# A change to a kernel

A Trainium2 kernel in raw Bass. Each change is traced through the code before it is run; then its result is given, and at the end why.

## The inputs

From the reference program:

~~~python
D_MODEL = 1024
BATCH = 1
SEQ = 128
DEPTH = 2
DEC_BATCH = 1
DEC_SEQ = 256
PAST_LEN = 128
GRID_W = 64
N_HEADS = 8
N_KV_HEADS = 4
HEAD_DIM = 64
KV_GROUP = N_HEADS // N_KV_HEADS
ROPE_THETA = 10000.0
Q_BLOCK = 128
ATTN_Q_W = N_HEADS * HEAD_DIM
ATTN_KV_W = N_KV_HEADS * HEAD_DIM
GMLP_GROUPS = 4
GMLP_CHUNK = 128
GMLP_GROUP_W = 128
GMLP_W = GMLP_GROUPS * GMLP_GROUP_W
DN_HEADS = 4
DN_DK = 128
DN_DV = 128
DN_W = DN_HEADS * DN_DV
DN_CHUNK = 64
CONV_K = 5
N_DIR = 2
N_BRANCH = 3
BRANCH_W = 512
IN_SIZES = (ATTN_Q_W, ATTN_KV_W, ATTN_KV_W, GMLP_W, GMLP_W, 3 * DN_W, N_DIR * DN_HEADS, N_DIR * DN_HEADS, DN_W, N_BRANCH * D_MODEL)
IN_W = sum(IN_SIZES)
FFN_DIM = 2816
N_EXPERTS = 8
TOP_K = 2
EXPERT_DIM = 1408
N_MOD = 6
EPS = 1e-6
kernel_name = 'hybrid_diffusion_prefix_trunk_step'
~~~

The reference program's inputs, by name, type and shape:

~~~text
x_prompt: float32 [1, 128, 1024]
x_sample: float32 [1, 256, 1024]
cache_attn_k: float32 [1, 2, 128, 4, 64]
cache_attn_v: float32 [1, 2, 128, 4, 64]
state_delta: float32 [1, 2, 2, 4, 128, 128]
c: float32 [1, 1024]
c_ctx: float32 [1024]
ada_w: float32 [2, 1024, 6144]
ada_b: float32 [2, 6144]
norms: float32 [2, 4, 1024]
w_in: float32 [2, 1024, 7184]
qk_norm: float32 [2, 2, 64]
gmlp_norm: float32 [2, 512]
gmlp_ws: float32 [2, 4, 128, 128]
gmlp_bs: float32 [2, 4, 128]
dn_conv: float32 [2, 5, 1536]
dn_a_log: float32 [2, 2, 4]
dn_dt_bias: float32 [2, 2, 4]
dn_norm: float32 [2, 128]
w_branch: float32 [2, 3, 512, 1024]
w_out: float32 [2, 1024, 1024]
ffn_w_gate: float32 [1, 1024, 2816]
ffn_w_up: float32 [1, 1024, 2816]
ffn_w_down: float32 [1, 2816, 1024]
moe_router: float32 [1, 1024, 8]
moe_w_gate: float32 [1, 8, 1024, 1408]
moe_w_up: float32 [1, 8, 1024, 1408]
moe_w_down: float32 [1, 8, 1408, 1024]
~~~

## The kernel

This version passes the check below. Parts that the changes do not touch are left out, as marked.

~~~python
import math
from contextlib import ExitStack
import numpy as np
import concourse.bass as bass
from concourse import mybir
F32 = mybir.dt.float32
F32R = mybir.dt.float32r
BF16 = mybir.dt.bfloat16
U32 = mybir.dt.uint32
I32 = mybir.dt.int32
ALU = mybir.AluOpType
ACT = mybir.ActivationFunctionType
AX = mybir.AxisListType
P = 128
D = 1024
KT = D // P
DEPTH = 2
CTX, LAT = 128, 256
TOK = CTX + LAT
NT = TOK // P
# ... lines 21 to 41 left out
    at = [expert_at(item, side) for item, side in BY_RANK]
# ... lines 43 to 64 left out
ADA_AT = (dict(p=(4, 5, 6), d0=(7,), d1=(), oc=(8, 9), wo=(10, 11), nb=(12, 13), n4=(14, 15)),
          dict(p=(16, 17), d0=(18,), d1=(), oc=(19, 20), wo=(21,), nb=(22, 23), n4=()))
P_AT = (4, 7, 10)
ADA_U = 12
ADA_M, ADA_G = 32, 4
ADA_SETS = [ADA_FIRST] + [at[spot] for at in ADA_AT for spot in ("p", "d0", "d1", "oc", "wo", "nb", "n4") if at[spot]]
# ... lines 71 to 78 stand in the diff
           at_s=12, at_m=12, at_e=12, at_t=12, at_pt=12, at_pv=12, at_n=3, at_ot=3, at_o=3,
           b_mm=3, b_v=3, b_t=3, b_ev=3,
           d_x=9, d_d0=6, d_e=12, d_pool=6, d_m=6, d_mt=3, d_t1=6, d_ct=30, d_w=15, d_we=30,
           d_tt=12, d_uu=15, d_tu=27, d_uvk=6, d_uwe=6, d_kd=6,
           s_ws=12, s_vn=6, s_z=6, s_st=6, s_o=6, s_or=6,
           oc_sq=2, oc_v=4, oc_mm=3, oc_ev=3, gsig=4,
           br_mm=24, br_ev=8, wo_mm=1, o_up=18, o_lo=18,
# ... lines 86 to 88 left out
def constants():
# ... lines 90 to 104 left out
    parts.append((np.arange(P)[:, None] % ADA_M == np.arange(ADA_W)[None, :]))
# ... lines 106 to 114 left out
        by_rows.append(-1.0 * np.where(half0, low, up))
    parts.append(by_rows[0])
    e = np.arange(NE)
    parts += [i <= j, np.tile(np.arange(P) + 1.0, (P, 1)), np.tile((e[None] < e[:, None]).reshape(1, -1), (P, 1)),
              np.tile(np.arange(NI), (P, 1)), np.tile(rank_tables().reshape(1, -1), (P, 1))]
# ... lines 120 to 126 stand in the diff
          gmlp_norm, gmlp_ws, gmlp_bs, dn_conv, dn_a_log, dn_dt_bias, dn_norm, w_branch, w_out, ffn_g, ffn_u, ffn_d,
          router, moe_g, moe_u, moe_d, xpark, y_prompt, y_sample, new_k, new_v, new_s):
    ctx = ExitStack()
    with ctx:
        def sb(name, n, dt=F32):
# ... lines 132 to 142 left out
        H = sb_at("hT", KT * TOK)
        GT = sb_at("gates", 24 * TOK)
        CV = sb_at("conv", 12 * COUT)
        KK_ = sb("ktok", NT * 512)
        OT = sb_at("oT", 12 * TOK)
        RX = sb_at("work", 10240)
# ... lines 149 to 151 left out
        modv = sb("modv", DEPTH * 96)
        sm = sb("small", SMALL)
        def v3(ap, a):
            return ap.rearrange("p (a b) -> p a b", a=a)
        hT, xt = v3(H[:, :], KT), v3(RX[:, 0:NT * D], NT)
        steps = [CV[:, 0:D]] * NT, [H[:, D * t:D * (t + 1)] for t in range(NT)]
        junk = RX[:, 5120:6144]
        gain_rows = v3(RX[:, 3072:5120], 2), v3(OT[:, 2304:4352], 2)
# ... lines 160 to 169 left out
        eps1, eps128, one1 = (cst[:, 770 + i:771 + i] for i in range(3))
        iota8 = cst[:, 773:773 + NE]
        ada_sel = cst[:, 773 + NE:773 + NE + ADA_W]
        c_eye = 773 + NE + ADA_W
# ... lines 174 to 177 left out
        HQ = [slice(32 * g, 32 * (g + 1)) for g in range(DNH)]
        nrmT = rows[:, 0:64].rearrange("p (l a k) -> p l a k", l=DEPTH, a=4)
        adab = rows[:, 64:160].rearrange("p (l m) -> p l m", l=DEPTH)
        bsT = rows[:, 176:184].rearrange("p (l g) -> p l g", l=DEPTH)
        cwT = rows[:, 184:304].rearrange("p (l j n) -> p l j n", l=DEPTH, j=CONV_K)
        mod = modv[:, :].rearrange("p (l a k s) -> p l a k s", l=DEPTH, a=6, k=KT)
# ... lines 184 to 209 left out
        CH = slice(0, CHUNK), slice(CHUNK, P)
        def lane_bank(b, x, half=0):
# ... lines 212 to 239 left out
        ada_buf = RX[:, 6144:7168]
# ... lines 241 to 261 left out
        xslots, yslots = (nc.dram_tensor(n, (NI * SLOTS, D), F32, kind="Internal").ap() for n in ("xslots", "yslots"))
# ... lines 263 to 265 left out
        ytok, xs = gt(D), gt(D)
# ... lines 267 to 270 left out
        before, item = v3(route[:, 2 * P:2 * P + NE * NE], NE), route[:, 2 * P + NE * NE:2 * P + NE * NE + NI]
# ... lines 272 to 292 left out
        side_xs = RX[:, 3072:3072 + D]
# ... lines 294 to 296 left out
        yrow = h2tok, v3(ring[:, 0:NT * D], NT)
        grow, gjunk = v3(ring[:, SLOT:SLOT + 2 * D], 2), ring[:, 2 * SLOT:2 * SLOT + D]
# ... lines 299 to 301 left out
        def small(n):
            off[0] += n
            assert off[0] <= SMALL
            return sm[:, off[0] - n:off[0]]
        ba = v3(small(48), NT)
        beta, gg, t1, t2, beg, edec, eg = (v3(small(24), NT) for _ in range(7))
        gcs = v3(small(24), NT)
        table = small(NI + 2).bitcast(I32)
        gm = small(48).rearrange("p (t c n) -> p t c n", t=NT, c=2)
        egl = small(48).rearrange("p (t c n) -> p t c n", t=NT, c=2)
        expa, dtb = small(8), small(8)
# ... lines 313 to 319 stand in the diff
        baw = OT[:, 4224:4352]
        baT = KK_[0:16, 1024:1024 + TOK]
        dngain = sb("dngain", DK)
        diag = v3(sb("diag", TOK)[:, :], NT)
        rtw = sb("routerw", KT * NE + ADA_M - NE)
# ... lines 325 to 329 left out
        S = {n: sem(n) for n in PER}
        (cst_in, mask_in, rows_in, x_in, bf_ok, rt_mm, rt_ev, side_out, sc_ok, ada_mm, ada_ev, ada_t, ada_cp, mod_ok, lw_in, cache_in, parked,
         unparked, kv_out, st_out, st_in, y_out, gu_g, gu_u, gu_s, gu_f, gu_hi, gu_h, w_hi, w_lo, down_mm, rl_mm, rl_e, ht_mm, ht_ev, route_in,
         ots_full, mw_hi, mv_lo, th_mm, hh_ok, hl_ok, ga_lo, mg_mm, msg_ok, mh_ok, ga_mm, ga_ev, dn_mm, yt_ok,
         route_ok, s_zero, zero_out, rows0, rows1, rows2, xs_in, ys_out, y_a, y_s, xo_ev, sp_turn, act_step, dve_step, pool_step) = (sem(n) for n in (
            "cst_in mask_in rows_in x_in bf_ok rt_mm rt_ev side_out sc_ok ada_mm ada_ev ada_t ada_cp mod_ok lw_in cache_in parked "
            "unparked kv_out st_out st_in y_out gu_g gu_u gu_s gu_f gu_hi gu_h w_hi w_lo down_mm rl_mm rl_e ht_mm ht_ev route_in "
# ... lines 337 to 341 left out
        def y_of(t):
            return banks[:, 512 * Y_BANK[t]:512 * Y_BANK[t] + D]
# ... lines 344 to 360 left out
        def side_pieces(b):
            n = side_cols(b, 1)
            return [(slice(0, P), slice(0, n))] + ([(CH[0], slice(n, 256))] if n < 256 else [])
# ... lines 364 to 384 left out
        def wait(eng, name, layer, n):
            if PER[name] * layer + n > 0:
                eng.wait_ge(S[name], PER[name] * layer + n)
        def linker(eng, step):
            n = [0]
            def link(ins):
                n[0] += 1
                ins.then_inc(step, 1)
                eng.wait_ge(step, n[0])
# ... lines 394 to 396 left out
        FF_GU, FF_DN = 11, 6
        order = [("ada", n) for n in ADA_FIRST]
        for layer, at in enumerate(ADA_AT):
            for ada, first, last in (("", 0, 2), (0, 2, 3), (1, 3, 4), (2, 4, 7), ("d0", 7, 9), ("d1", 9, 14), ("oc", 14, 18), ("wo", 18, 20), ("nb", 0, 0)):
                order += [("ada", n) for n in (at["p"][ada:ada + 1] if ada in (0, 1, 2) else at[ada] if ada else ())]
                order += [(kind, layer, i) for i in range(first, last) for kind in (("w", "w_hi") if 7 <= i < 14 else ("w",))]
            if layer == 0:
                order += [(kind, i) for i in range(FF_GU + FF_DN) for kind in ("ff", "ff_hi")]
            order += [("ada", n) for n in at["n4"]]
# ... lines 406 to 416 left out
        def wblock(layer, i, m, split=False):
            s0 = slot(at_ring("w", layer, i)) * SLOT
            return v3((ringS if split else ring)[:, s0:s0 + SLOT], KT)[:, :, P * m:P * (m + 1)]
        def raw_unit(layer, i, split=False):
# ... lines 421 to 448 left out
        def freed(eng, unit):
# ... lines 450 to 454 left out
            elif kind in ("w", "w_hi"):
# ... lines 456 to 460 left out
                else:
                    wait(eng, *(("wo_mm", layer, 1) if i == 18 else ("y_mm", layer, NT)))
            elif at[0] < FF_GU:
                eng.wait_ge(gu_u, 2 * (at[0] + 1))
            elif at[0] < FF_GU + FF_DN - 1:
                eng.wait_ge(down_mm, at[0] - FF_GU + 1)
            else:
                wait(eng, "y_mm", 0, 2 * NT)
# ... lines 469 to 474 left out
        def ff_parts(j):
            u = at_ring("ff", j)
            r0, h0 = slot(u) * SLOT, slot(u + 1) * SLOT
            n, parts = (KT * 256, 2) if j < FF_GU else (len(ff_rows(j - FF_GU)) * D, 1)
# ... lines 479 to 582 left out
        def _(sp):
# ... lines 584 to 586 left out
            sp.dma_start(xt[:, 0], x_prompt[0]).then_inc(x_in, 16)
            sp.dma_start(xt[:, 1:3], x_sample[0].rearrange("(t p) n -> p t n", p=P)).then_inc(x_in, 16)
            for u, (kind, *at) in enumerate(order):
                if u == 1:
                    sp.wait_ge(rows_in, 96)
                if kind == "w" and at[1] == 4:
                    wait(sp, "xt_p", at[0], KT)
                    sp.dma_start(xpark.rearrange("p (t n) -> p t n", t=NT), xt).then_inc(parked, 16)
# ... lines 595 to 601 left out
                if kind == "w" and at[1] == 9:
                    sp.wait_ge(s_zero, at[0] + 1)
                    sp.dma_start((xslots, yslots)[at[0]].rearrange("(i p) n -> p i n", p=P),
                                 RX[:, 6144:7168].unsqueeze(1).to_broadcast([P, NI, D])).then_inc(zero_out, 16)
# ... lines 606 to 628 left out
                else:
                    ks = ff_rows(at[0] - FF_GU)
                    load(u, wslot(u, len(ks), D), ffn_d[0, P * ks.start:P * ks.stop].rearrange("(k p) n -> p k n", p=P))
            def moe_load(e, j, v):
                ex = slice(0, 1) if e is None else bass.ds(e, 1)
                g, k, n = m_shape(j)
                r = slice(P * m_first(j), P * (m_first(j) + k))
# ... lines 636 to 644 left out
            def slot_rows(x, i):
                one = slice(i, i + 1) if isinstance(i, int) else bass.ds(i, 1)
# ... lines 647 to 671 left out
            wait(sp, "y_mm", 1, NT)
# ... lines 673 to 717 left out
        def _(pool):
# ... lines 719 to 731 left out
            for layer in range(DEPTH):
                wait(pool, "xk", layer, 0)
# ... lines 734 to 770 left out
                for pair in range(3):
                    if pair:
                        wait(pool, "s_or", layer, 2 * pair)
                    for d in range(2):
                        t = TILE[pair][d]
                        h4 = slice(4 * d, 4 * d + 4)
# ... lines 777 to 804 left out
                pool.dma_start(xt, xpark.rearrange("p (t n) -> p t n", t=NT)).then_inc(unparked, 16)
# ... lines 806 to 809 left out
            pool.wait_ge(zero_out, 16 * DEPTH)
# ... lines 811 to 831 left out
            pool.wait_ge(unparked, 16 * DEPTH)
            pool.wait_ge(kv_out, 32 * DEPTH)
            pool.wait_ge(st_out, 32 * DEPTH)
        @block.tensor
        def _(pe):
# ... lines 837 to 846 left out
            def ada_quad(n, half, b):
# ... lines 848 to 853 left out
                for j in range(ADA_G):
                    k = ADA_G * half + j
                    last = mm(B[b][ADA_M * j:ADA_M * (j + 1), :], scP[:, k, ADA_W - 2 - 2 * c:ADA_W - 2 - 2 * c + ADA_M],
# ... lines 857 to 859 left out
            def ada_turn(units, b, buf):
                w = 2 * len(units)
                pe.wait_ge(ada_ev, set_end(units))
                for m in range(4):
                    last = mm(B[b][:, w * m:w * (m + 1)], buf[:, m * P:(m + 1) * P], ada_sel[:, 0:w], start=True, stop=True)
                last.then_inc(ada_t, 1)
            def ada_quads(units, b):
                for n in units:
                    for half in range(2):
                        ada_quad(n, half, b)
            def turn_x(layer, idx, between=None, ks=range(KT)):
                for k in ks:
                    if k == 4 and between:
                        between()
                    if k >= 4:
                        wait(pe, "h_d" if k % 2 else "h_a", layer, 4 * idx + (k - 4) // 2 + 1)
                    for t in range(NT):
                        if k == 0:
                            wait(pe, "x_dg", layer, NT * idx + t + 1)
                        last = mm(B[T_BANK[k % 4]][:, t * P:(t + 1) * P], xt[:, t, k * P:(k + 1) * P], diag[:, t], start=True, stop=True)
                    last.then_inc(S["xt_p"], 1)
            def gain_row(layer, a, g, half, b):
# ... lines 882 to 884 left out
                last.then_inc(S["gr_mm"], 1)
# ... lines 886 to 901 left out
            def token_tiles(layer, n, i, between=None):
                for g in range(2):
# ... lines 904 to 911 left out
                    for t in range(NT):
# ... lines 913 to 919 left out
                        ts = slice(t * P, (t + 1) * P)
# ... lines 921 to 928 left out
                    if g == 0 and between:
                        between()
            for layer in range(DEPTH):
                at = ADA_AT[layer]
                def unit(i):
                    return at_ring("w", layer, i)
                if layer == 0:
                    pe.wait_ge(sc_ok, 1)
                    turn_x(layer, 0, ks=range(4))
                    ada_quads(ADA_FIRST, 0)
                    ada_turn(ADA_FIRST, 0, KK_)
# ... lines 940 to 946 stand in the diff
                        if n == P_AT[q]:
                            for half in range(2):
                                ada_quad(u, half, 2)
                        elif n == P_AT[q] + 1 and u == at["p"][-1]:
                            ada_turn(at["p"], 2, KK_)
# ... lines 952 to 1034 left out
                def scores(i):
# ... lines 1036 to 1038 left out
                    for b in range(2):
                        r = slice(64 * b, 64 * b + 64)
# ... lines 1041 to 1104 left out
                for pair in range(3):
# ... lines 1106 to 1127 left out
                    if dn_ada:
                        ada_turn(dn_ada, 0, dn_rows)
# ... lines 1130 to 1204 left out
                ada_quads(at["oc"], 6)
# ... lines 1206 to 1210 left out
                ada_turn(at["oc"], 6, KK_)
                wait(pe, "oc_ev", layer, 3)
                for m in range(8):
# ... lines 1214 to 1219 left out
                    i, cs = 14 + m // 2, slice((m % 2) * P, (m % 2 + 1) * P)
                    raw, low = raw_unit(layer, i), raw_unit(layer, i, True)
                    for b in range(3):
# ... lines 1223 to 1227 left out
                        for k in range(4):
                            q = 4 * b + k
                            if i == 14:
                                last = mm(out, raw[:, q, cs], oT[:, b, k], start=k == 0, stop=k == 3)
                            else:
                                high = wb_hi[(i - 15) % 2]
                                mm(out, high[:, q, cs], o_hi[:, q], start=k == 0, stop=False)
                                mm(out, high[:, q, cs], o_lo[:, q], start=False, stop=False)
                                last = mm(out, low[:, q, cs], o_hi[:, q], start=False, stop=k == 3)
                        last.then_inc(S["br_mm"], 1)
                ada_quads(at["wo"], 0)
# ... lines 1239 to 1242 left out
                ada_turn(at["wo"], 0, ada_buf)
                wait(pe, "o_lo", layer, O_LO.index("me7") + 1)
                for t in range(NT):
                    if t == NT - 1:
                        pe.wait_ge(ada_cp, set_end(at["wo"]))
                    for half in range(2):
                        out, ts, low = y_of(t)[:, 512 * half:512 * (half + 1)], slice(t * P, (t + 1) * P), raw_unit(layer, 18 + half, True)
# ... lines 1250 to 1259 left out
                        if half:
                            last.then_inc(S["y_mm"], 1)
                        elif t == NT - 1:
                            last.then_inc(S["wo_mm"], 1)
                    if t == 0:
                        for half in range(2):
                            wait(pe, "gr_ev", layer, half + 1)
                            gain_row(layer, 2, 1, half, 2 + half)
                wait(pe, "gr_ev", layer, 4)
                wait(pe, "xk", layer, 2)
                ada_quads(at["nb"], 7)
                turn_x(layer, 1)
                ada_turn(at["nb"], 7, ada_buf)
# ... lines 1273 to 1296 left out
                if layer == 0:
                    gate_up(0)
                    pe.wait_ge(mod_ok, 4)
                    pe.wait_ge(ada_cp, set_end(at["nb"]))
# ... lines 1301 to 1307 left out
                    wait(pe, "gr_ev", layer, 8)
                    for u in range(FF_DN):
# ... lines 1310 to 1314 left out
                        for t in range(NT):
                            if u == 0 and t == NT - 1:
                                pe.wait_ge(gu_h, FG)
                            ts = slice(t * P, (t + 1) * P)
                            for half in range(2):
                                out, cs = y_of(t)[:, 512 * half:512 * (half + 1)], slice(512 * half, 512 * (half + 1))
                                for k in ks:
# ... lines 1322 to 1327 stand in the diff
                            last.then_inc(down_mm, 1)
                else:
                    for k in range(KT):
                        wait(pe, "h_d" if k % 2 else "h_a", layer, 4 + k // 2 + 1)
                        last = mm(B[6][ADA_M * (k % 4):ADA_M * (k % 4 + 1), 0:TOK], rtw[:, NE * k:NE * k + ADA_M], hT[:, k], start=k < 4, stop=k >= 4)
# ... lines 1333 to 1343 left out
                    for n in range(1, 2 * NT):
                        if n == 2 * NT - 1:
                            pe.wait_ge(ada_cp, set_end(at["nb"]))
# ... lines 1347 to 1396 left out
                    def side_turn(s, b):
                        pe.wait_ge(side_g, gated(s, b))
                        for m in range(2):
                            part = CH[0] if P * m >= side_cols(b, 1) else slice(0, P)
# ... lines 1401 to 1492 left out
                            pair_visit(item_v, v)
                        elif item_v is not None:
                            main_visit(item_v, v)
                    pe.wait_ge(route_ok, 5)
                    n_items = pe.value_load(table[0:1, NI:NI + 1], min_val=N_FIX, max_val=MAX_ITEMS)
# ... lines 1498 to 1505 stand in the diff
        @block.scalar
        def _(act):
            go = nc.scalar.activation
            link = linker(act, act_step)
            def copy(out, in_):
                return go(out, in_, ACT.Copy)
            act.wait_ge(rt_ev, 5)
            go(scP[:, :, ADA_W - 2:ADA_W], rows[:, 160:176].rearrange("p (s k) -> p k s", s=2), ACT.Silu).then_inc(sc_ok, 1)
            def y_root(layer, idx, t):
# ... lines 1515 to 1520 stand in the diff
                link(go(junk, xt[:, t], ACT.Square, accum_out=xss[:, t:t + 1]))
                go(xss[:, t:t + 1], xss[:, t:t + 1], ACT.Sqrt, bias=eps1, scale=1.0 / D).then_inc(S["x_rt"], 1)
            def row_copies(layer, idx, qs, bank):
                for q in qs:
                    wait(act, "gr_mm", layer, 4 * idx + q + 1)
                    copy(gain_rows[idx][:, q // 2, 512 * (q % 2):512 * (q % 2 + 1)], B[bank[q]][:, :]).then_inc(S["gr_ev"], 1)
            def h_upper(layer, idx, split=True, between=None):
                act.wait_ge(mod_ok, 4 * layer + 2 * idx + 1)
                for k in range(0, KT, 2):
                    if k == 2 and between:
                        between()
                    wait(act, "xt_p", layer, KT * idx + k + 1)
                    for s, lo, hi in SEG:
                        last = go(hT[:, k, lo:hi], B[T_BANK[k % 4]][:, lo:hi], ACT.Identity, bias=mod[:, layer, 3 * idx, k, s:s + 1],
                                  scale=mod[:, layer, 3 * idx + 1, k, s:s + 1])
                    last.then_inc(S["h_a"], 1)
                    if split:
                        for i, made in enumerate(("h_a", "h_d")):
                            wait(act, made, layer, 4 * idx + k // 2 + 1)
                            copy(hT_hi[:, k + i], hT[:, k + i]).then_inc(S["h_hi"], 1)
# ... lines 1541 to 1553 left out
            def ff_upper(j, it=None, only=slice(0, 2)):
# ... lines 1555 to 1559 left out
            def ada_copy(units, b, buf):
                act.wait_ge(ada_mm, units[-1] + 1)
                copy(buf[:, 0:512], B[b][:, :]).then_inc(ada_ev, 1)
            for layer in range(DEPTH):
                at = ADA_AT[layer]
# ... lines 1565 to 1568 left out
                if layer == 0:
                    act.wait_ge(x_in, 32)
                    for t in range(NT):
                        x_root(layer, 0, t)
                    ada_copy(ADA_FIRST, 0, KK_)
                if layer == 0:
                    h_upper(layer, 0, between=lambda: upper_w(0, 0, 0))
                    act.wait_ge(bf_ok, 1)
                else:
                    upper_w(layer, 0, 0)
                    h_upper(layer, 0)
                    act.wait_ge(ada_cp, set_end(ADA_AT[0]["n4"]))
# ... lines 1581 to 1585 left out
                for j in range(12):
# ... lines 1587 to 1590 left out
                    if j == P_AT[len(at["p"]) - 1]:
                        ada_copy(at["p"], 2, KK_)
# ... lines 1593 to 1610 left out
                go(GT[:, 12 * CROW:12 * CROW + 8 * COUT], CV[:, 0:8 * COUT], ACT.Square).then_inc(S["dsq"], 1)
# ... lines 1612 to 1614 left out
                go(dsq[:, 0], B[2][:, 0:COUT], ACT.Sqrt, bias=eps128, scale=float(DK))
                go(dsq[:, 1], B[3][:, 0:COUT], ACT.Sqrt, bias=eps1).then_inc(S["droot"], 1)
# ... lines 1617 to 1623 left out
                go(asq, qkv[:, :, 0:768], ACT.Square).then_inc(S["a_sq"], 1)
# ... lines 1625 to 1628 left out
                link(go(t2, t2, ACT.Exp, scale=-1.0))
                go(expa, expa, ACT.Exp)
                go(t2, t2, ACT.Ln, bias=one1).then_inc(S["ba_l"], 1)
                wait(act, "a_ss", layer, 1)
                go(ass, ass, ACT.Sqrt, bias=eps1, scale=1.0 / HD).then_inc(S["a_rt"], 1)
# ... lines 1634 to 1643 left out
                for t in range(NT):
                    link(go(gsc, vB[:, t], ACT.Square, accum_out=vss[:, t:t + 1]))
                go(vss, vss, ACT.Sqrt, bias=eps1, scale=1.0 / 512).then_inc(S["v_rt"], 1)
# ... lines 1647 to 1655 left out
                for i in range(6):
                    wait(act, "tr_mm", layer, i + 1)
                    if i < 3:
                        go(qTt[:, :, i * P:(i + 1) * P], v3(B[2 + i][:, :], 4), ACT.Copy, scale=HD ** -0.5).then_inc(S["tr_ev"], 1)
# ... lines 1660 to 1667 left out
                for i in range(n_at + 4):
                    if i < n_at:
# ... lines 1670 to 1676 left out
                        for b in range(2):
                            h = 8 * t + 4 * (j // 2) + 2 * b + j % 2
                            last = go(Pb[:, i % 2, b, 0:w], B[2 + 2 * (i % 2) + b][:, 0:w], ACT.Exp, bias=anm[:, 2 * i + b:2 * i + b + 1],
                                      accum_out=ars[:, h:h + 1])
# ... lines 1681 to 1700 left out
                for pair in range(3):
                    gates_of(pair, "head")
                    if pair < 2 and at[("d0", "d1")[pair]]:
                        ada_copy(at[("d0", "d1")[pair]], 0, dn_rows)
# ... lines 1705 to 1723 left out
                go(RX[:, 0:1536], OT[:, 3072:4608], ACT.Square).then_inc(S["oc_sq"], 1)
                wait(act, "oc_v", layer, 1)
                go(oss, oss, ACT.Sqrt, bias=eps1, scale=1.0 / DK).then_inc(S["oc_sq"], 1)
                for t in range(NT):
                    evac(T_Z + t, zs[:, t], ACT.Silu)
                ada_copy(at["oc"], 6, KK_)
# ... lines 1730 to 1768 left out
                ada_copy(at["wo"], 0, ada_buf)
                split_out("w18b")
                split_out("w19a")
                split_out("w19b")
                row_copies(layer, 0, range(4), (2, 3, 2, 3))
                y_root(layer, 0, 0)
# ... lines 1775 to 1785 stand in the diff
                        act.wait_ge(gu_h, idx - 1)
                    go(sgb[:, r], B[r][:, 0:TOK], ACT.Silu).then_inc(gu_s, 1)
                if layer == 0:
                    def unit(j, it=None):
# ... lines 1790 to 1796 stand in the diff
                    with act.Fori(0, 2) as it:
                        for j in range(1, 1 + FF_LOOP):
                            unit(j, it)
                    for j in range(1 + 2 * FF_LOOP, FF_GU):
# ... lines 1801 to 1815 stand in the diff
                    m_upper(act, 1, 0, 0)
                    act.wait_ge(ht_mm, 2 * NT)
                    for n in range(2 * NT):
                        copy(h2tok[:, n // 2, 512 * (n % 2):512 * (n % 2 + 1)], B[H_BANK[n]][:, :]).then_inc(ht_ev, 1)
                    m_upper(act, 1, 1, 0)
                    act.wait_ge(route_ok, 2)
# ... lines 1822 to 1846 left out
                    def side_silu(s, b):
                        act.wait_ge(side_mm, side_done(s, 2 * b + 1))
                        for ps, cs in side_pieces(b):
                            last = go(side_sg[s % 2][ps, cs], side_bank(s)[ps, cs], ACT.Silu)
# ... lines 1851 to 1948 left out
            link(go(vss, vss, ACT.Sqrt, bias=eps1, scale=0.0))
            for q, b in enumerate((0, 1, 5, 7)):
                wait(act, "gr_mm", DEPTH - 1, 4 + q + 1)
                copy(grow[:, q // 2, 512 * (q % 2):512 * (q % 2 + 1)], B[b][:, :]).then_inc(S["gr_ev"], 1)
            def scaled(t):
                act.wait_ge(moved[t], 64)
                go(yrow[0][:, t], yrow[0][:, t], ACT.Copy, scale=m8[:, 8 * t:8 * t + 1]).then_inc(y_a, 1)
            def sum_root(t):
                act.wait_ge(y_s, t + 1)
                link(go(gjunk, yrow[0][:, t], ACT.Square, accum_out=vss[:, t:t + 1]))
                go(vss[:, t:t + 1], vss[:, t:t + 1], ACT.Sqrt, bias=eps1, scale=1.0 / D).then_inc(S["y_rt"], 1)
# ... lines 1960 to 1966 left out
        def _(dve):
# ... lines 1968 to 1982 left out
            def ada_take(units, b):
                n_u = len(units)
                layer, i0 = divmod(units[0], ADA_U)
                dve.wait_ge(ada_t, set_end(units))
                dst = mod[:, layer].rearrange("p a k s -> p (a k) s")[:, 4 * i0:4 * (i0 + n_u)].rearrange("p (u m) s -> p u m s", u=n_u)
                bias = adab[:, layer, 4 * i0:4 * (i0 + n_u)].rearrange("p (u m) -> p u m", u=n_u).unsqueeze(3).to_broadcast([P, n_u, 4, 2])
                v.tensor_tensor(dst, B[b][:, 0:8 * n_u].rearrange("p (m u s) -> p u m s", m=4, u=n_u), bias, ALU.add).then_inc(ada_cp, 1)
                for i in [i0 + u for u in range(n_u) if i0 + u in ADA_DONE]:
                    dve.wait_ge(ada_cp, set_end(units))
                    a, g = ADA_DONE[i]
                    m = mod[:, layer, a]
                    if a in (1, 4):
# ... lines 1995 to 2004 stand in the diff
                v.tensor_scalar(diag[:, t], ident, xss[:, t:t + 1], None, ALU.mult).then_inc(S["x_dg"], 1)
            def h_lower(layer, idx, split=True, between=None):
                def lower_h(k):
                    wait(dve, "h_hi", layer, KT * idx + k + 1)
                    v.tensor_tensor(hT_lo[:, k], hT[:, k], hT_hi[:, k].bitcast(F32), ALU.subtract).then_inc(S["h_v"], 1)
                dve.wait_ge(mod_ok, 4 * layer + 2 * idx + 1)
                for k in range(1, KT, 2):
                    wait(dve, "xt_p", layer, KT * idx + k + 1)
                    for s, lo, hi in SEG:
                        last = v.tensor_scalar(hT[:, k, lo:hi], B[T_BANK[k % 4]][:, lo:hi], mod[:, layer, 3 * idx + 1, k, s:s + 1],
                                               mod[:, layer, 3 * idx, k, s:s + 1], ALU.mult, ALU.add)
                    last.then_inc(S["h_d"], 1)
                    if split:
                        if k > 1:
                            lower_h(k - 2)
                        lower_h(k - 1)
                    if k == 1 and between:
                        between()
                if split:
                    lower_h(KT - 1)
            for layer in range(DEPTH):
                at = ADA_AT[layer]
# ... lines 2027 to 2030 left out
                if layer == 0:
                    dve.wait_ge(cst_in, 16)
                    for t in range(NT):
                        x_diag(layer, 0, t)
                    dve.wait_ge(mask_in, 16)
                    v.tensor_copy(lmask[:, :], RX[:, 6144:6144 + NMASK]).then_inc(bf_ok, 1)
                    ada_take(ADA_FIRST, 0)
                if layer == 0:
                    h_lower(layer, 0, between=lambda: lower_block(0, 0))
                else:
                    lower_block(0, 0)
                    h_lower(layer, 0)
# ... lines 2043 to 2045 left out
                for j in range(12):
# ... lines 2047 to 2049 left out
                    for k in range(1, CONV_K):
                        ins = v.scalar_tensor_tensor(cv[:, j], pre[:, j, k:k + COUT], w[:, k:k + 1], cv[:, j], ALU.mult, ALU.add)
# ... lines 2052 to 2054 left out
                    if j - 1 == P_AT[len(at["p"]) - 1]:
                        ada_take(at["p"], 2)
# ... lines 2057 to 2064 left out
                v.reciprocal(dsq[:, 0:2], dsq[:, 0:2]).then_inc(S["qkn"], 1)
# ... lines 2066 to 2072 left out
                note(v.tensor_tensor(t1, ba[:, :, 8:16], dtb.unsqueeze(1).to_broadcast([P, NT, 8]), ALU.add), "ba_v", layer, 1)
                wait(dve, "a_sq", layer, 1)
                v.tensor_reduce(ass, asq.rearrange("p t (h d) -> p (t h) d", d=HD), AX.X, ALU.add).then_inc(S["a_ss"], 1)
                wait(dve, "ba_l", layer, 1)
                link(v.scalar_tensor_tensor(gg, t1, 0.0, t2, ALU.max, ALU.add))
# ... lines 2078 to 2081 left out
                link(v.reciprocal(ass, ass))
# ... lines 2083 to 2091 left out
                for t in (1, 2):
# ... lines 2093 to 2099 left out
                    last = v.tensor_tensor(x2, rt[2], rt[3], ALU.add)
# ... lines 2101 to 2111 left out
                link(v.reciprocal(vss, vss))
# ... lines 2113 to 2117 left out
                for t in range(NT):
                    wait(dve, "b_mm", layer, t + 1)
                    for g in range(4):
                        gs = slice(g * P, (g + 1) * P)
                        last = v.scalar_tensor_tensor(uB[:, t, gs], B[2 + t][:, gs], bsT[:, layer, g:g + 1], uB[:, t, gs],
                                                      ALU.add, ALU.mult)
                    last.then_inc(S["b_v"], 1)
                n_at = 4 * NT
                for i in range(n_at + 3):
# ... lines 2127 to 2132 left out
                    if i >= 6 and i % 4 == 2:
# ... lines 2134 to 2136 left out
                        link(v.reciprocal(rinv, rinv))
# ... lines 2138 to 2142 left out
                for pair in range(3):
# ... lines 2144 to 2153 left out
                    if pair < 2 and at[("d0", "d1")[pair]]:
                        ada_take(at[("d0", "d1")[pair]], 0)
# ... lines 2156 to 2168 left out
                    for d in range(2):
                        last = v.tensor_tensor(D_U[d], D_U[d], eye, ALU.add)
# ... lines 2171 to 2174 left out
                    for c in range(2):
                        last = v.tensor_tensor(D_T[c], D_T[c], eye, ALU.add)
# ... lines 2177 to 2179 left out
                    for s in range(1, LAST + 1):
                        wait(dve, "d_uu", layer, 5 * pair + s)
                        for d in range(2):
                            last = v.tensor_tensor(D_U[d], D_U[d], lane_bank(4, d), ALU.add)
                        note(last, "d_tu", layer, 9 * pair + 2 * s - 1)
                        if s < LAST:
                            wait(dve, "d_tt", layer, 4 * pair + s)
                            for c in range(2):
                                last = v.tensor_tensor(D_T[c], D_T[c], lane_bank(3, c), ALU.add)
                            note(last, "d_tu", layer, 9 * pair + 2 * s)
                        lower_gates(splits_by(pair, f"u{s}"))
                    for step in range(2):
# ... lines 2192 to 2207 left out
                        for d in range(2):
                            last = v.tensor_tensor(state[:, d], state[:, d], v3(B[4 + 3 * d][:, :], 4), ALU.add)
# ... lines 2210 to 2213 left out
                    for d in range(2):
# ... lines 2215 to 2217 left out
                        else:
                            ins = v.tensor_tensor(osum[:, t], B[3 + 3 * d][:, :], osum[:, t], ALU.add)
                        note(ins, "s_or", layer, 2 * pair + d + 1)
                wait(dve, "oc_sq", layer, 1)
                v.tensor_reduce(oss, RX[:, 0:1536].rearrange("p (n e) -> p n e", e=DK), AX.X, ALU.add).then_inc(S["oc_v"], 1)
                wait(dve, "oc_sq", layer, 2)
                link(v.reciprocal(oss, oss))
# ... lines 2225 to 2230 left out
                ada_take(at["oc"], 6)
# ... lines 2232 to 2241 left out
                def merge(m):
# ... lines 2243 to 2248 left out
                    link(v.tensor_tensor(btmp[0], btmp[0], btmp[1], ALU.add))
                    note(v.tensor_tensor(merged[:, m], btmp[0], btmp[2], ALU.add), "br_ev", layer, m + 1)
# ... lines 2251 to 2274 left out
                ada_take(at["wo"], 0)
                low_out("w19a")
                low_out("w19b")
                def lower_parts(j, it=None, only=slice(0, 2)):
                    for g, (raw, hi, lo) in list(enumerate(ff_parts(j)))[only]:
                        dve.wait_ge(w_hi, ff_part(j, it, g))
# ... lines 2281 to 2292 stand in the diff
                    hi, lo = (x[:, bass.ds(idx, 1)].rearrange("p a n -> p (a n)") for x in (hid_hi, hid_lo))
                    v.tensor_tensor(hidf[:, r], B[2 + r][:, 0:TOK], sgb[:, r], ALU.mult).then_inc(gu_f, 1)
                    dve.wait_ge(gu_f, idx + 1)
                    v.tensor_copy(hi, hidf[:, r]).then_inc(gu_hi, 1)
                    dve.wait_ge(gu_hi, idx + 1)
                    v.tensor_tensor(lo, hidf[:, r], hi.bitcast(F32), ALU.subtract).then_inc(gu_h, 1)
                def unit(j, it=None):
                    lower_parts(j + 1, it)
# ... lines 2301 to 2307 stand in the diff
                    with dve.Fori(0, 2) as it:
                        for j in range(1, 1 + FF_LOOP):
                            unit(j, it)
                    for j in range(1 + 2 * FF_LOOP, FF_GU):
                        unit(j)
                    for u in range(1, FF_DN):
                        lower_parts(FF_GU + u)
# ... lines 2315 to 2325 stand in the diff
                            dve.wait_ge(side_mm, side_done(s, j))
                        m_lower(dve, v, j, h, i, mv_lo)
                    h_lower(layer, 1, False)
                    ada_take(at["nb"], 7)
                    v.tensor_reduce(quarter_sum, ident.rearrange("p (g r) -> p r g", g=4)[:, 0:NE], AX.X, ALU.add)
                    v.tensor_scalar(selz[:, NT * NE:], iota8, 0.0, None, ALU.mult)
# ... lines 2332 to 2347 left out
                    v.tensor_tensor(sel, *picks, ALU.add).then_inc(route_ok, 1)
# ... lines 2349 to 2355 left out
                    def choose_items():
                        link(v.scalar_tensor_tensor(key, cnt, float(NE), iota8, ALU.mult, ALU.subtract))
                        link(v.tensor_scalar(key[:, 0:1], key[:, 0:1], float(2 * NE * TOK), None, ALU.add))
                        link(v.tensor_tensor(tri8, key.unsqueeze(1).to_broadcast([P, NE, NE]), bc(key, NE), ALU.is_gt))
                        link(v.tensor_reduce(nrank, tri8, AX.X, ALU.add))
# ... lines 2361 to 2364 left out
                        link(v.tensor_reduce(given, looked, AX.X, ALU.add))
                        link(v.tensor_tensor(over, cnt, given[:, :, 2], ALU.subtract))
                        link(v.tensor_scalar(nit, over, 0.0, None, ALU.is_gt))
                        link(v.scalar_tensor_tensor(nit, over, float(SLOTS), nit, ALU.is_gt, ALU.add))
                        link(v.tensor_tensor(tri8, before, nit.unsqueeze(1).to_broadcast([P, NE, NE]), ALU.mult))
                        link(v.tensor_reduce(e_lo, tri8, AX.X, ALU.add))
                        link(v.tensor_scalar(e_lo, e_lo, float(N_FIX), None, ALU.add))
                        link(v.tensor_tensor(e_hi, e_lo, nit, ALU.add))
                    def fill_table():
# ... lines 2374 to 2378 left out
                        link(v.tensor_tensor(own, own, own3, ALU.add))
                        link(v.tensor_tensor(own2, own, iota8.unsqueeze(1).to_broadcast([P, NI, NE]), ALU.mult))
                        link(v.tensor_reduce(it_e, own2, AX.X, ALU.add))
# ... lines 2382 to 2384 left out
                    def place_rows():
                        link(v.scalar_tensor_tensor(to_rest, e_lo, float(SLOTS), given[:, :, 2], ALU.mult, ALU.subtract))
                        link(v.scalar_tensor_tensor(to_rest, to_rest, -1.0, given[:, :, 1], ALU.add, ALU.subtract))
# ... lines 2388 to 2390 left out
                        link(v.tensor_tensor(ranked, rank, first, ALU.add))
                        link(v.scalar_tensor_tensor(past, rank, float(SLOTS), jump, ALU.is_gt, ALU.mult))
                        link(v.tensor_tensor(ranked, ranked, past, ALU.add))
                        link(v.tensor_tensor(past, rank, room, ALU.is_gt))
                        link(v.tensor_tensor(past, past, rest, ALU.mult))
                        link(v.tensor_tensor(ranked, ranked, past, ALU.add))
# ... lines 2397 to 2399 left out
                        for j, pk in enumerate(picks):
                            last = v.tensor_reduce(place2[:, :, j], pk, AX.X, ALU.add)
                        link(last)
                        v.tensor_copy(row_of, place2.rearrange("p t j -> p (t j)")).then_inc(route_ok, 1)
                    def weights():
                        dve.wait_ge(rl_e, 1)
                        link(v.tensor_scalar(m8[:, 0::8], m8[:, 1::8], 1.0, None, ALU.add))
                        link(v.reciprocal(m8[:, 0::8], m8[:, 0::8]))
                        link(v.tensor_tensor(m8[:, 1::8], m8[:, 1::8], m8[:, 0::8], ALU.mult))
                    def lower(j, i, s=None, between=None):
                        for h in parts_of(j):
                            if h and between is not None:
                                between()
                            half_lower(j, h, i, s)
                    def gathered_half(i, half):
                        dve.wait_ge(ga_ev, 2 * i + half + 1)
                        ks = slice(4 * half, 4 * half + 4)
# ... lines 2417 to 2421 left out
                    def side_gate(s, b):
                        dve.wait_ge(side_s, gated(s, b))
                        for ps, cs in side_pieces(b):
                            up = slice(256 + cs.start, 256 + cs.stop)
                            last = v.tensor_tensor(side_h[s % 2][ps, cs], side_bank(s)[ps, up], side_sg[s % 2][ps, cs], ALU.mult)
                        last.then_inc(side_g, 1)
                    def hidden_lower(b, i):
                        dve.wait_ge(hh_ok, M_BLK * i + b + 1)
                        n = b_width(b) // P
                        ks = slice(4 * b, 4 * b + n)
# ... lines 2432 to 2437 left out
                    def item_lower(i, last, v_=None, between=None):
                        for b in range(M_BLK - 1):
                            lower(2 * b + 2, i, between=None if b else between)
# ... lines 2441 to 2499 left out
                        item_lower(i, False)
                    item_lower(last_item, True)
                    break
            def y_sum(t):
                dve.wait_ge(y_a, t + 1)
# ... lines 2505 to 2511 stand in the diff
                v.tensor_tensor(yrow[0][:, t], yrow[0][:, t], xt[:, t], ALU.add).then_inc(xo_ev, 1)
            y_sum(0)
            y_sum(1)
            y_add(0)
            y_sum(2)
# ... lines 2517 to 2521 left out
_OUTS = [(1, CTX, D), (1, LAT, D), (1, DEPTH, CTX, KVH, HD), (1, DEPTH, CTX, KVH, HD), (1, DEPTH, 2, DNH, DK, DK)]
# ... lines 2523 to 2538 left out
~~~

## The check

Each version is built for the chip and then run in the instruction-level simulator with its race detector on. The run must end, and the outputs must be finite and agree with the reference within bounds. A version can fail by a data race, a semaphore race, a deadlock, NaN or inf, wrong values, a read of memory that it has not written, or a refusal by the build. The simulator fills memory that was never written with NaN and refuses most reads of bytes that still belong to an earlier tile.

## Change 1, to the kernel above

~~~diff
--- before.py
+++ after.py
@@ -71,8 +71,9 @@
 ADA_SET = {n: i for i, units in enumerate(ADA_SETS) for n in units}
 ADA_W = 2 * max(len(units) for units in ADA_SETS)
 ADA_DONE = {3: (1, 0), 5: (2, 1), 9: (4, 2), 11: (5, 3)}
+Y_RT = 5
 PER = dict(proj_mm=N_PROJ, proj_ev=N_PROJ, x_rt=6, x_dg=6, xt_p=16, h_a=8, h_d=8, h_hi=16, h_v=16,
-           y_mm=6, y_rt=6, xk=6, gr_mm=8, gr_ev=8,
+           y_mm=6, y_rt=Y_RT + NT, xk=6, gr_mm=8, gr_ev=8,
            pads=1, conv=12, silu=3, dsq=1, dst=9, droot=1, qkn=9, kvt_mm=6, kvt_ev=6,
            ba_v=1, ba_l=1, g_ok=1, gc_mm=1, gc_v=1, gc_e=1, beg=1,
            a_sq=1, a_ss=1, a_rt=1, a_ok=1, tr_mm=6, tr_ev=6, v_rt=1, v_ok=1,
@@ -120,7 +121,7 @@
     return np.ascontiguousarray(np.concatenate([np.asarray(x, np.float32) for x in parts], 1))
 NRES = 5 * P + 128 + 2 + 3 + NE + ADA_W + 3 * CHUNK
 NMASK = (2 * len(LEVELS) + 1) * CHUNK
-SMALL = 834 + KT * (ADA_W - 2)
+SMALL = 835 + KT * (ADA_W - 2)
 NROUTE = 2 * P + NE * NE + NI + 4 * NE
 NCST = NRES + NMASK + NROUTE
 def build(nc, cst_d, x_prompt, x_sample, cache_k, cache_v, state_in, c, c_ctx, ada_w, ada_b, norms, w_in, qk_norm,
@@ -313,7 +314,7 @@
         stats = small(108)
         ass, amx, anm, ars = stats[:, 0:36], stats[:, 36:60], stats[:, 60:84], stats[:, 84:108]
         vss, oss = small(3), small(12)
-        xss, yss = small(3), small(3)
+        xss, yss, yhalf = small(3), small(3), small(1)
         m8, i8, i8f = (stats[:, 24 * i:24 * (i + 1)] for i in range(3))
         oh0, oh1, comb = (v3(small(24), NT) for _ in range(3))
         scP = small(KT * (ADA_M + ADA_W - 2)).rearrange("p (k m) -> p k m", k=KT)
@@ -940,7 +941,7 @@
                     turn_x(layer, 0, ks=range(4, KT))
                     pe.wait_ge(ada_cp, set_end(ADA_FIRST))
                 else:
-                    turn_x(layer, 0, lambda: ada_turn(ADA_AT[0]["n4"], 7, ada_buf))
+                    turn_x(layer, 0)
                 for n in range(12):
                     feature_tile(layer, n)
                     for q, u in enumerate(at["p"]):
@@ -1322,6 +1323,8 @@
                                     mm(out, hid_hi[:, k, ts], hi[:, k - ks.start, cs], start=k == 0, stop=False)
                                     mm(out, hid_hi[:, k, ts], lo[:, k - ks.start, cs], start=False, stop=False)
                                     last = mm(out, hid_lo[:, k, ts], hi[:, k - ks.start, cs], start=False, stop=k == FG - 1)
+                                if u == FF_DN - 1 and t == NT - 1 and half == 0:
+                                    last.then_inc(down_mm, 1)
                             if u == FF_DN - 1:
                                 last.then_inc(S["y_mm"], 1)
                         if u < FF_DN - 1:
@@ -1498,8 +1501,9 @@
                     with pe.Fori(FIRST, n_items) as i:
                         main_visit(i)
                 if at["n4"]:
+                    ada_quads(at["n4"], 3)
                     wait(pe, "xk", layer, NT + 2)
-                    ada_quads(at["n4"], 7)
+                    ada_turn(at["n4"], 7, ada_buf)
             pe.wait_ge(mod_ok, 4 * DEPTH)
             for q, b in enumerate((0, 1, 5, 7)):
                 gain_row(DEPTH - 1, 5, q // 2, q % 2, b)
@@ -1515,6 +1519,16 @@
                 wait(act, "y_mm", layer, NT * idx + t + 1)
                 link(go(junk, y_of(t), ACT.Square, accum_out=yss[:, t:t + 1]))
                 go(yss[:, t:t + 1], yss[:, t:t + 1], ACT.Sqrt, bias=eps1, scale=1.0 / D).then_inc(S["y_rt"], 1)
+            def y_first(layer, idx):
+                act.wait_ge(*((down_mm, FF_DN) if idx else (S["wo_mm"], layer + 1)))
+                link(go(junk[:, 0:512], y_of(NT - 1)[:, 0:512], ACT.Square, accum_out=yhalf))
+                go(yhalf, yhalf, ACT.Identity, bias=eps1, scale=1.0 / D).then_inc(S["y_rt"], 1)
+            def y_second(layer, idx):
+                root = yss[:, NT - 1:NT]
+                wait(act, "y_mm", layer, NT * (idx + 1))
+                go(junk[:, 512:D], y_of(NT - 1)[:, 512:D], ACT.Square, accum_out=root).then_inc(S["y_rt"], 1)
+                wait(act, "y_rt", layer, Y_RT * idx + NT + 1)
+                go(root, root, ACT.Sqrt, bias=yhalf, scale=1.0 / D).then_inc(S["y_rt"], 1)
             def x_root(layer, idx, t):
                 if layer or idx:
                     wait(act, "xk", layer, t + 1 if idx else t + 1 - NT)
@@ -1775,11 +1789,11 @@
                 x_root(layer, 1, 0)
                 y_root(layer, 0, 1)
                 x_root(layer, 1, 1)
-                y_root(layer, 0, 2)
+                y_first(layer, 0)
+                y_second(layer, 0)
+                x_root(layer, 1, 2)
                 if layer == 0:
                     ff_upper(0, None, slice(0, 1))
-                ada_copy(at["nb"], 7, ada_buf)
-                x_root(layer, 1, 2)
                 def silu(idx, r, later):
                     act.wait_ge(gu_g, idx + 1)
                     if later:
@@ -1790,7 +1804,7 @@
                         ff_upper(j + 1, it)
                         for r in range(2):
                             silu(2 * j + r + (2 * FF_LOOP * it if it is not None else 0), r, j > 0)
-                    h_upper(layer, 1)
+                    h_upper(layer, 1, between=lambda: ada_copy(at["nb"], 7, ada_buf))
                     ff_upper(0, None, slice(1, 2))
                     unit(0)
                     row_copies(layer, 1, range(4), ROW_BANK)
@@ -1801,15 +1815,17 @@
                         unit(j)
                     for u in range(1, FF_DN):
                         ff_upper(FF_GU + u)
+                    link(go(yss, yss, ACT.Sqrt, bias=eps1, scale=0.0))
                     y_root(layer, 1, 0)
                     y_root(layer, 1, 1)
+                    y_first(layer, 1)
+                    y_second(layer, 1)
                     x_root(1, 0, 0)
-                    y_root(layer, 1, 2)
                     x_root(1, 0, 1)
-                    ada_copy(at["n4"], 7, ada_buf)
+                    ada_copy(at["n4"], 3, ada_buf)
                     x_root(1, 0, 2)
                 else:
-                    h_upper(layer, 1, False)
+                    h_upper(layer, 1, False, lambda: ada_copy(at["nb"], 7, ada_buf))
                     act.wait_ge(ada_t, set_end(at["nb"]))
                     for h in parts_of(0):
                         m_upper(act, 0, h, 0)
@@ -1995,10 +2011,20 @@
                         link(v.tensor_scalar(m, m, 1.0, None, ALU.add))
                     v.tensor_tensor(m, m, bc(nrmT[:, layer, g], 2), ALU.mult).then_inc(mod_ok, 1)
             def add_step(layer, idx, t):
-                wait(dve, "y_rt", layer, NT * idx + t + 1)
+                wait(dve, "y_rt", layer, Y_RT * idx + t + 1)
                 link(v.reciprocal(yss[:, t:t + 1], yss[:, t:t + 1]))
                 link(v.scalar_tensor_tensor(steps[idx][t], y_of(t), yss[:, t:t + 1], gain_rows[idx][:, 0 if t == 0 else 1], ALU.mult, ALU.mult))
                 v.tensor_tensor(xt[:, t], xt[:, t], steps[idx][t], ALU.add).then_inc(S["xk"], 1)
+            def last_gain(layer, idx, half):
+                cs = slice(512 * half, 512 * (half + 1))
+                wait(dve, "y_rt", layer, Y_RT * idx + NT + half)
+                return v.tensor_tensor(steps[idx][NT - 1][:, cs], y_of(NT - 1)[:, cs], gain_rows[idx][:, 1, cs], ALU.mult)
+            def last_step(layer, idx):
+                t = NT - 1
+                link(last_gain(layer, idx, 1))
+                wait(dve, "y_rt", layer, Y_RT * (idx + 1))
+                link(v.reciprocal(yss[:, t:t + 1], yss[:, t:t + 1]))
+                v.scalar_tensor_tensor(xt[:, t], steps[idx][t], yss[:, t:t + 1], xt[:, t], ALU.mult, ALU.add).then_inc(S["xk"], 1)
             def x_diag(layer, idx, t):
                 wait(dve, "x_rt", layer, NT * idx + t + 1)
                 link(v.reciprocal(xss[:, t:t + 1], xss[:, t:t + 1]))
@@ -2281,12 +2307,12 @@
                         v.tensor_tensor(lo, raw, hi.bitcast(F32), ALU.subtract).then_inc(w_lo, 1)
                 dve.wait_ge(unparked, 16 * (layer + 1))
                 wait(dve, "gr_ev", layer, 4)
-                for t in range(NT):
+                for t in range(NT - 1):
                     add_step(layer, 0, t)
-                    if t == NT - 1:
-                        if layer == 0:
-                            lower_parts(0, None, slice(0, 1))
                     x_diag(layer, 1, t)
+                last_gain(layer, 0, 0)
+                last_step(layer, 0)
+                x_diag(layer, 1, NT - 1)
                 def hidden(idx, r):
                     dve.wait_ge(gu_s, idx + 1)
                     dve.wait_ge(gu_u, idx + 1)
@@ -2301,7 +2327,7 @@
                     for r in range(2):
                         hidden(2 * j + r + (2 * FF_LOOP * it if it is not None else 0), r)
                 if layer == 0:
-                    h_lower(layer, 1)
+                    h_lower(layer, 1, between=lambda: lower_parts(0, None, slice(0, 1)))
                     ada_take(at["nb"], 7)
                     lower_parts(0, None, slice(1, 2))
                     unit(0)
@@ -2315,11 +2341,12 @@
                     wait(dve, "gr_ev", layer, 8)
                     add_step(layer, 1, 0)
                     add_step(layer, 1, 1)
+                    last_gain(layer, 1, 0)
+                    last_step(layer, 1)
                     x_diag(1, 0, 0)
-                    add_step(layer, 1, 2)
                     x_diag(1, 0, 1)
+                    ada_take(at["n4"], 7)
                     x_diag(1, 0, 2)
-                    ada_take(at["n4"], 7)
                 else:
                     def half_lower(j, h, i, s=None):
                         if s is not None and h == 0:
@@ -2505,7 +2532,7 @@
                 v.scalar_tensor_tensor(yrow[0][:, t], yrow[1][:, t], m8[:, 8 * t + 1:8 * t + 2], yrow[0][:, t],
                                        ALU.mult, ALU.add).then_inc(y_s, 1)
             def y_add(t):
-                wait(dve, "y_rt", DEPTH - 1, NT + t + 1)
+                wait(dve, "y_rt", DEPTH - 1, Y_RT + t + 1)
                 wait(dve, "gr_ev", DEPTH - 1, 8)
                 link(v.reciprocal(vss[:, t:t + 1], vss[:, t:t + 1]))
                 link(v.scalar_tensor_tensor(yrow[0][:, t], yrow[0][:, t], vss[:, t:t + 1], grow[:, 0 if t == 0 else 1], ALU.mult, ALU.mult))
~~~

### Trace

1. Hunks in order.
- Constants: `Y_RT = 5`, and the `y_rt` entry of `PER` becomes `Y_RT + NT` = 8 (was 6).
- `SMALL` 834 to 835; a new column `yhalf = small(1)`.
- PE layer 1 start: `turn_x(layer, 0)` loses its `between` that turned n4.
- PE down loop: one extra `down_mm` increment at u = FF_DN-1, t = 2, half 0.
- PE end of layer 0: n4 quads go to bank 3, then the `xk` wait, then `ada_turn` into bank 7.
- ACT: new `y_first`, `y_second` (`yhalf`, `yss`, `junk`, `y_rt`, `wo_mm`, `down_mm`).
- ACT layer body: tile 2 uses the pair; the nb copy moves into `h_upper`; a preload Sqrt over `yss`; the n4 copy reads bank 3.
- DVE: `add_step` threshold uses `Y_RT*idx`; new `last_gain`, `last_step`; loops reordered; `lower_parts(0)` and the n4 take moved; `y_add` threshold uses `Y_RT`.

2. `small` asserts `off[0] <= SMALL`. One column is taken and one is added, so the assertion is no tighter than before.

3. Does `down_mm` reach the count that `y_first` awaits? Trips u = 0..4 each increment once under `if u < FF_DN - 1`, giving 5. At u = 5, t = 2, half 0 the new line adds the sixth on the last matmul of that half. `act.wait_ge(down_mm, FF_DN)` needs 6. `freed` awaits at most 5 of them. All come from PE, whose matmuls complete in order per the Trainium skill's TensorE page. For idx 0, `wo_mm` is incremented at t = 2, half 0, once per layer, and the wait is for `layer + 1`. Both counts agree.

4. Can ACT or DVE collide with PE while half 1 is being written? The halves of `y_of(2)` are 512 fp32 columns each, one bank apiece. `y_first` and `last_gain(.., 0)` read the first bank while PE writes the second. `last_gain` half 0 waits for `y_rt` 3, raised by the Identity that follows the linked Square, so ACT is off that bank. Half 1 waits for 4, raised by the second Square. In layer 0 no two engines meet on a bank.

5. Count `y_rt` in layer 0. For idx 0: `y_root` t = 0 gives 1, `y_root` t = 1 gives 2, `y_first` gives 3, the Square of `y_second` gives 4, its Sqrt gives 5. Waits are `add_step` 1 and 2, `last_gain` 3 and 4, `last_step` `Y_RT * 1` = 5. All match. For idx 1 the `if layer == 0` branch of ACT calls `y_root`, `y_root`, `y_first`, `y_second`: values 6, 7, 8, 9, 10. Waits are 6, 7, 8, 9 and `Y_RT * 2` = 10; `y_second` itself waits for 5 + 3 + 1 = 9. Layer 0 is consistent, and it ends at 10.

6. What base does layer 1 use? `wait` computes `PER[name] * layer + n`, and `PER["y_rt"]` is `Y_RT + NT` = 5 + 3 = 8. That is the number layer 1 itself raises (5 at idx 0, then 3 from `sum_root`). But the multiplier must be what layer 0 raised, which step 5 gives as 10. Before the change both layers raised 3 + 3 = 6, so one number served. Every layer 1 wait on `y_rt` is now two low.

7. Follow it. At layer 1, idx 0, DVE runs `wait(dve, "y_rt", 1, 1)`, that is 9. The semaphore has stood at 10 since layer 0 finished, so the wait falls through. Next comes `v.reciprocal(yss[:, 0:1], yss[:, 0:1])`. Do the waits ahead of it order it? They are `unparked` 32 and `wait(dve, "gr_ev", 1, 4)`. The second is raised by `row_copies(layer, 0, range(4), ...)`, which ACT issues immediately before `y_root(layer, 0, 0)`. So DVE is released just before ACT's `accum_out=yss[:, 0:1]` Square and the Sqrt in place on the same column. `unparked` comes from a pool DMA and says nothing about that Square. Nothing printed orders DVE's read and write of `yss[:, 0:1]` against ACT's writes.

8. The tail of the same step: `scalar_tensor_tensor` reads `y_of(0)` with that column while ACT's Square may be reading the same banks; the Trainium skill's PSUM page counts even two reads of one bank and quadrant by different engines as a collision. Tile 1 waits for 8 + 2 = 10, also already met; only the `x_diag` of tile 0 between them delays it. That `x_diag` waits on `x_rt`, and ACT raises it from `x_root(layer, 1, 0)` after `y_root` 0 and before `y_root` 1, so tile 1's column is unordered too.

9. `y_second` in layer 1 waits for 8 + 0 + 3 + 1 = 12. ACT's own count after `y_first` is 13, so the wait passes before the Square has completed, and the Sqrt reads `root` on the same engine unguarded. `y_add` waits for 8 + 5 + 1 = 14, while idx 0 ends at 15, so the last tiles are early as well.

10. Could the low base be a semaphore race or a hang instead? Only ACT raises `y_rt` in the printed lines, in program order, so the increments are not in competition. Thresholds that are too low cannot block anybody. What remains is unordered memory access.

11. Remaining places. n4 quads in bank 3: the last reader of that bank in layer 0 is `hidden` through `B[2 + r]`, and PE waited for `gu_h` FG before the last down tile at u = 0. ACT's copy of bank 3 raises `ada_ev`, awaited by `ada_turn` before `turn_x` can reuse any bank. Bank 7 is written after `xk` NT + 2, raised by `add_step(.., 1)`. No cycle appears: ACT reaches the n4 copy after x_root 0 and 1, which need xk 4 and 5 from DVE, and DVE raises those before its `ada_take`.

12. Shared `steps[0]` = `CV[:, 0:D]`: `last_gain(layer, 0, 0)` overwrites what `add_step` 1 reads in its final add. The `x_diag` between them waits for `x_rt`, which ACT raises after `xk` from that add. In layer 0 that closes it. The preload over `yss` in layer 0 follows `x_root(layer, 1, 2)`, which waited for `xk` 3, so earlier readers of `yss` are done.

13. The nb copy inside `h_upper` sits at k = 2; PE turns it after `turn_x`, and DVE takes it after `h_lower`, so nothing there waits in a circle. `lower_parts(0)` at k = 1 needs `w_hi` from `ff_upper(0, ...)`, which ACT issues before `h_upper`.

14. Weighing. The one fault is the base of 8 against 10 raised. It is certain on every schedule, because 10 is already reached before layer 1's first wait for 9. The race detector should meet it at `yss[:, 0:1]` in layer 1 between ACT's root and DVE's reciprocal; wrong values would follow otherwise, but only afterwards. The forecast is a data race.

Verdict before the run: it fails with a data race (chance of passing: 3 in 100).

### Result

The version failed with a data race.

~~~text
RaceCondition: Single-core race (core 0)
READ(small) without proper synchronization with prior op WRITE(small) which is Activation instruction #706, but this READ is only synchronized with Activation instructions through #705.
Prior Instruction I-13699 : ACT Activation wait:S[y_mm]>=7 out=[dt.float32@work_set+5120:[[10240, 128], [1, 1024]], dt.float32@small_set+495:[[883, 128], [1, 1]]] in=[dt.float32@bank_set+2048:[[4096, 128], [1, 1024]], 0, 1, 0] func=ActivationFunctionType.Square  update:S[act_step]++1
Current Instruction I-16466 : DVE Reciprocal wait:S[y_rt]>=9 out=[dt.float32@small_set+495:[[883, 128], [1, 1]]] in=[dt.float32@small_set+495:[[883, 128], [1, 1]]]  update:S[dve_step]++1
~~~

## Trying a fix

Steps 6 and 7 found this: the DVE Reciprocal on small_set+495, `yss[:, 0:1]`, waits for `y_rt` 9, which is 8 * 1 + 1, while the ACT Square behind `y_mm` 7 is `y_root(1, 0, 0)`. The base must be layer 0's 10, not layer 1's 8; this also cures steps 8 and 9.

~~~diff
--- before.py
+++ after.py
@@ -74,5 +74,5 @@
 Y_RT = 5
 PER = dict(proj_mm=N_PROJ, proj_ev=N_PROJ, x_rt=6, x_dg=6, xt_p=16, h_a=8, h_d=8, h_hi=16, h_v=16,
-           y_mm=6, y_rt=Y_RT + NT, xk=6, gr_mm=8, gr_ev=8,
+           y_mm=6, y_rt=2 * Y_RT, xk=6, gr_mm=8, gr_ev=8,
            pads=1, conv=12, silu=3, dsq=1, dst=9, droot=1, qkn=9, kvt_mm=6, kvt_ev=6,
            ba_v=1, ba_l=1, g_ok=1, gc_mm=1, gc_v=1, gc_e=1, beg=1,
~~~

Layer 1 now waits for 11 to 15 at idx 0, the values that its two `y_root` calls, `y_first` and `y_second` raise. `y_second` waits for 14, its own Square, and `y_add` for 16 to 18, raised by `sum_root`. The last total is 18, so no wait asks for too much. Layer 0 keeps base 0. The risk is a fault in layer 1 behind the first one, or a left-out use of `PER`; a pass is likely. Chance of passing: 88 in 100.

The patched version passed the check.

The pass confirms that base 10 orders layer 1's waits in the simulator, with `y_second` at 14 and `y_add` at 16 to 18; it was not run on a chip. The patch cures the fault with the one entry that all these waits share, and the printed lines show no other place to mend. It gives up no part of the change and adds no order beyond the intended waits.

## Why change 1 failed

The rule is the code's own: `wait` computes `PER[name] * layer + n`, so for layer 1 the entry must equal what layer 0 raised. Before the change both layers raised 3 + 3, and the entry 6 protected these lines. The Trainium skill's architecture page adds that engines synchronise only through semaphores. A chip could read a stale root, and overlapping reads of one bank and quadrant by two engines are a PSUM collision by the PSUM page.

The trace in hindsight. Steps 5 and 6 decided it and hold: the recount of what layer 0 raises, set against the base. Step 7 named the pair of accesses that the message prints. Step 9's numbers recompute for the failing version. In the patched version its waits become 14 and 16, and the last `y_add` wait, 18, equals the 18 raised. That total rests on one `sum_root` call per tile; the calls themselves, and the last calls of `y_add`, are in left-out lines. Step 11's "last reader" of bank 3 leans on `ROW_BANK` and `Y_BANK`, whose values are left out, and step 13's `w_hi` on the left-out body of `ff_upper`.

To carry over. When a change alters how often a per-layer semaphore is raised, recount what each earlier layer raises and compare it with the multiplier in the wait; a last layer with a different total must not set that multiplier.
